# A change to a kernel

A Trainium2 kernel in raw Bass. Each change is traced through the code before it is run; then its result is given, and at the end why.

## The inputs

From the reference program:

~~~python
D_MODEL = 1024
BATCH = 1
SEQ = 256
DEPTH = 1
CHUNK = 64
N_META = 16
Q_BLOCK = 128
ROPE_THETA = 10000.0
NORM_EPS = 1e-6
NEG_INF = -1e30
FOX_HEADS = 8
FOX_HEAD_DIM = 64
DSA_HEADS = 8
Q_RANK = 256
KV_RANK = 128
QK_NOPE_DIM = 64
QK_ROPE_DIM = 32
V_HEAD_DIM = 64
IDX_HEADS = 4
IDX_HEAD_DIM = 64
IDX_ROPE_DIM = 32
IDX_TOPK_MAX = 256
N_EXPERTS = 32
TOP_K = 4
D_EXPERT = D_MODEL
SWIGLU_ALPHA = 1.702
SWIGLU_LIMIT = 7.0
EXPERT_BLOCK = 128
FOX_WIDTH = FOX_HEADS * FOX_HEAD_DIM
DSA_WIDTH = DSA_HEADS * V_HEAD_DIM
IN_SPLITS = (FOX_WIDTH, FOX_WIDTH, FOX_WIDTH, FOX_HEADS, Q_RANK, KV_RANK, QK_ROPE_DIM, IDX_HEAD_DIM, IDX_HEADS, D_MODEL, D_MODEL)
D_IN = sum(IN_SPLITS)
kernel_name = 'hybrid_fox_dsa_moe_meta_layer'
_drawn_inputs = setup_inputs
def setup_inputs(seed: int = 0) -> dict:
    key = jax.random.key(seed)
    ks = jax.random.split(key, 24)
    f32 = jnp.float32
    L = DEPTH
    def nrm(k, shape, scale):
        return jax.random.normal(k, shape, f32) * scale
    def gain(k, shape):
        return 1.0 + 0.02 * jax.random.normal(k, shape, f32)
    return {
        'x': nrm(ks[0], (BATCH, SEQ, D_MODEL), 1.0),
        'meta_tokens': nrm(ks[1], (N_META, D_MODEL), 1.0),
        'norm_mix_g': gain(ks[2], (L, D_MODEL)),
        'w_in': nrm(ks[3], (L, D_MODEL, D_IN), D_MODEL ** -0.5),
        'b_forget': nrm(ks[4], (L, FOX_HEADS), 0.1),
        'q_norm_g': gain(ks[5], (L, Q_RANK)),
        'w_uq': nrm(ks[6], (L, Q_RANK, DSA_HEADS * (QK_NOPE_DIM + QK_ROPE_DIM)), Q_RANK ** -0.5),
        'kv_norm_g': gain(ks[7], (L, KV_RANK)),
        'w_uk': nrm(ks[8], (L, DSA_HEADS, QK_NOPE_DIM, KV_RANK), KV_RANK ** -0.5),
        'w_uv': nrm(ks[9], (L, DSA_HEADS, KV_RANK, V_HEAD_DIM), KV_RANK ** -0.5),
        'w_qidx': nrm(ks[10], (L, Q_RANK, IDX_HEADS * IDX_HEAD_DIM), Q_RANK ** -0.5),
        'kidx_ln_g': gain(ks[11], (L, IDX_HEAD_DIM)),
        'kidx_ln_b': nrm(ks[12], (L, IDX_HEAD_DIM), 0.02),
        'w_branch_a': nrm(ks[13], (L, FOX_WIDTH, D_MODEL), FOX_WIDTH ** -0.5),
        'w_branch_b': nrm(ks[14], (L, DSA_WIDTH, D_MODEL), DSA_WIDTH ** -0.5),
        'w_out': nrm(ks[15], (L, D_MODEL, D_MODEL), D_MODEL ** -0.5),
        'norm_ffn_g': gain(ks[16], (L, D_MODEL)),
        'w_router': nrm(ks[17], (L, D_MODEL, N_EXPERTS), D_MODEL ** -0.5),
        'b_router': nrm(ks[18], (L, N_EXPERTS), 0.01),
        'w_gate_up': nrm(ks[19], (L, N_EXPERTS, D_MODEL, 2 * D_EXPERT), D_MODEL ** -0.5),
        'b_gate_up': nrm(ks[20], (L, N_EXPERTS, 2 * D_EXPERT), 0.01),
        'w_down': nrm(ks[21], (L, N_EXPERTS, D_EXPERT, D_MODEL), D_EXPERT ** -0.5),
        'b_down': nrm(ks[22], (L, N_EXPERTS, D_MODEL), 0.01),
        'norm_final_g': gain(ks[23], (D_MODEL,)),
    }
def setup_inputs(seed=0):
    import zlib
    import numpy as np
    out = dict(_drawn_inputs(seed))
    spreads = {}
    factors = {'kv_norm_g': 3.241, 'b_gate_up': 8.0, 'b_down': 8.0, 'norm_final_g': 2.904}
    for name, (base, spread) in spreads.items():
        noise = np.random.default_rng([zlib.crc32(name.encode()), seed]).standard_normal(out[name].shape)
        drawn = base * np.exp(spread * noise) if base else spread * noise
        out[name] = jnp.asarray(drawn.astype(out[name].dtype))
    for name, factor in factors.items():
        out[name] = (out[name] * factor).astype(out[name].dtype)
    return out
~~~

## The kernel

This version passes the check below. Parts that the changes do not touch are left out, as marked.

~~~python
import concourse.bass as bass
from concourse import mybir
from contextlib import ExitStack
P = 128
D = 1024
SEQ = 256
META = 16
KEYS = META + SEQ
CH = D // P
HEADS = 8
HD = 64
NOPE, ROPE = 64, 32
QK = NOPE + ROPE
QRANK, KVRANK = 256, 128
IH, ID = 4, 64
TOPK_SEL = 64
EXPERTS, TOPK = 32, 4
ARENA = 31800
CAP = 64
PAIRS = EXPERTS // 2
RCOLS = EXPERTS + 2
EPS = 1e-6
NEG = -1e30
RANK0 = 1000.0
TAKEN = -3e38
C_QA, C_KA, C_VA, C_MID = 0, 512, 1024, 1536
MID = 8 + QRANK + KVRANK + ROPE + ID + IH
C_GA = C_MID + MID
C_GB = C_GA + D
D_IN = C_GB + D
M_F, M_CQ, M_CKV, M_KR, M_KI, M_IW = 0, 8, 264, 392, 424, 488
TILES = [(P, META), (P, META + P), (META, 0)]
WIDTH = [META + P, META + 2 * P]
K_ID, K_LT, K_ONE, K_FM, K_CM, K_IOTA, K_COS, K_SIN = 0, 128, 256, 384, 656, 928, 992, 1040
K_THR = 1088
KCOLS = 1092
SLOT = 2048
NSLOT = 8
MIX_LOADS = 24
GU_ROWS = 4
DN_ROWS = 2 * GU_ROWS
EWIDTH = GU_ROWS * 2 * D
ESLOT = 2 * NSLOT * SLOT // EWIDTH
GU_LOADS = CH // GU_ROWS
EXPERT_LOADS = GU_LOADS + 1
PASS_LOADS = EXPERTS * EXPERT_LOADS
PASS_USES = PASS_LOADS // ESLOT
QUARTERS = 4
QWIDTH = EWIDTH // QUARTERS
UNROLL = 2
TURN_LOADS = 2 * UNROLL * EXPERT_LOADS
TURN_USES = TURN_LOADS // ESLOT
TURNS = PAIRS // UNROLL
KEPT = D // 2 // P
REFILL_END = 3 * ESLOT
LOAD_TURNS = (PASS_LOADS - ESLOT - REFILL_END) // TURN_LOADS
BIAS_TURN = 3
LAST_READ = [("mid", 2)] * 2 + [("ka", 1), ("ka", 3), ("qa", 1), ("qa", 3)] + [("va", 2)] * 2 \
    + [("gate", 2 * m + 1) for m in range(8)] + [("ba", 3)] * 2 + [("bb", 3)] * 2 \
    + [None] * 2 + [("out", 1, 1)] * 2
V_MIX, V_FFN, V_Q, V_KV, V_ROWS = 0, 8, 16, 18, 19
LATENT = 32
# ... lines 63 to 91 left out
def attention_items():
    return [(b, t, 2 * pair + u) for b in range(2) for pair in range(HEADS // 2) for u in range(2) for t in range(2)]
WARM_UP = 3
ROT = 6
def build(nc, x, meta, w_in, b_forget, w_uq, w_uk, w_uv, w_qidx, kln_g, kln_b, w_a, w_b, w_out,
# ... lines 97 to 99 left out
    ALU, ACT, AX = mybir.AluOpType, mybir.ActivationFunctionType, mybir.AxisListType
    JOBS = mixer_jobs()
    JOB = {name: n for n, name in enumerate(JOBS)}
    ITEMS = attention_items()
    ctx = ExitStack()
    with ctx:
        def sb(name, cols, dt=f32):
            return ctx.enter_context(nc.sbuf_tensor(name, [P, cols], dt))
        def sem(name):
            return ctx.enter_context(nc.semaphore(name))
# ... lines 110 to 114 left out
        biasT = sb("biasT", 16 * EXPERTS)
# ... lines 116 to 127 left out
        arena = sb("arena", ARENA)
        at = [0]
        def take(n):
            at[0] += n
            assert at[0] <= ARENA, at[0]
            return arena[:, at[0] - n:at[0]]
# ... lines 134 to 147 left out
        logf = take(4 * 24)
        freed = at[0]
        gaS = take(CH * SEQ)
        gbS = take(CH * SEQ)
        oaT = take(4 * SEQ).rearrange("p (c k) -> p c k", c=4)
        obT = take(4 * SEQ).rearrange("p (c k) -> p c k", c=4)
        at[0] = tail = max(at[0], 15 * D)
        xnT = take(CH * KEYS).rearrange("p (c k) -> p c k", c=CH)
        qcat = take(HEADS * SEQ)
# ... lines 157 to 165 left out
        ukT = take(512)
        assert at[0] - tail >= NSLOT * SLOT
        more = arena[:, tail:tail + NSLOT * SLOT]
        rel = oaT.rearrange("p c k -> p (c k)")[:, 0:3 * KEYS]
        wq = gaS.rearrange("p (c n) -> p c n", c=2)
# ... lines 171 to 183 left out
        pT = [half[:, n * 640:(n + 1) * 640] for half in (pT, late) for n in range(2)]
        logf = logf.rearrange("p (a n) -> p a n", a=4)
        at[0] = 0
        hs = take(2 * D).rearrange("p (t n) -> p t n", t=2)
        gl = take(2 * D)
        hT = gl.rearrange("p (c k) -> p c k", c=CH)
        fin = gl.rearrange("p (t n) -> p t n", t=2)
        gl = gl[:, 0:D]
        xg = take(CH * P).rearrange("p (c j) -> p c j", c=CH)
        braw = arena[0:EXPERTS, at[0]:at[0] + 2 * D]
        spare = arena[:, at[0]:at[0] + D]
        glu, lin, sg, act = [take(512) for _ in range(4)]
        gfin = take(D)
        pick = take(2 * P).rearrange("p (t j) -> p t j", t=2)
        pickg = take(4 * P).rearrange("p (e t j) -> p e t j", e=2, t=2)
        gz = take(2 * EXPERTS).rearrange("p (t e) -> p t e", t=2)
        assert at[0] <= freed
        at[0] = freed
        bdn = take(D)[0:EXPERTS, :]
        yr = take(512)
        pickgT = take(2 * P)
        gT = take(2 * P)[0:EXPERTS, :]
        kept = take(KEPT * D)
        assert at[0] <= tail
        ident = kst[:, K_ID:K_ID + P]
        ltri = kst[:, K_LT:K_LT + P]
        ones = kst[:, K_ONE:K_ONE + P]
        fmask = kst[:, K_FM:K_FM + KEYS]
# ... lines 212 to 216 left out
        psum = ctx.enter_context(nc.psum_tensor("psum", [P, 8 * 512], f32))
        bank = [psum[:, n * 512:(n + 1) * 512] for n in range(8)]
        def banks(a, b):
            return psum[:, a * 512:b * 512]
        s_x = [sem(f"x_tile{t}_loaded") for t in range(3)]
        s_vec = sem("feature_vectors_loaded")
        s_vec2 = sem("latent_vectors_loaded")
        s_idn = sem("identity_loaded")
        s_kst = sem("constants_loaded")
        s_bias = sem("biases_loaded")
        s_mixw = sem("small_mixer_weights_loaded")
        s_btf = sem("biases_transposed")
        s_bT = sem("biases_in_sbuf")
        s_late = sem("late_vectors_loaded")
        s_wr = sem("router_loaded")
# ... lines 232 to 238 left out
        end_loaded = [[sem(f"quarter{q}_of_slot{n}_loaded_for_last_expert") for q in range(QUARTERS - 1)]
                      for n in range(ESLOT)]
        filled = [sem(f"bank{n}_filled") for n in range(ROT)]
        emptied = [sem(f"bank{n}_emptied") for n in range(ROT)]
        s_clear = sem("pool_cleared")
        s_ss = sem("x_squares_summed")
# ... lines 245 to 312 left out
        def job_bank(name):
            return bank[JOB[name] % ROT]
        def fill_begin(pe, name):
            n = JOB[name]
            if n >= ROT:
                pe.wait_ge(emptied[n % ROT], n // ROT)
        def fill_end(last, name):
            last.then_inc(filled[JOB[name] % ROT], 1)
        def wait_filled(eng, name):
            eng.wait_ge(filled[JOB[name] % ROT], JOB[name] // ROT + 1)
        def empty_end(last, name):
            last.then_inc(emptied[JOB[name] % ROT], 1)
        def wait_emptied(eng, name):
            eng.wait_ge(emptied[JOB[name] % ROT], JOB[name] // ROT + 1)
        def slot_done(eng, tb, o):
            idx = GU_LOADS + o
            eng.wait_ge(wide_used[idx % ESLOT], tb * (QUARTERS * TURN_USES) + QUARTERS * (idx // ESLOT + 1))
        def cols(first, n):
            return slice(first, first + n) if isinstance(first, int) else bass.ds(first, n)
        def strided(row, c, j):
            return row.rearrange("q (b p j) -> q b j p", p=P, j=j)[:, c // j, c % j, :]
        def slot(n):
            return ring[:, (n % NSLOT) * SLOT:(n % NSLOT + 1) * SLOT]
        def eslot(k):
            home, n = divmod(k % ESLOT, ESLOT // 2)
            return (ring if home else more)[:, n * EWIDTH:(n + 1) * EWIDTH]
        w_in_v = w_in[0].rearrange("(c p) n -> p c n", p=P)
        def load(sp, n, dst, src):
            if n >= NSLOT:
                wait_filled(sp, LAST_READ[n - NSLOT])
            sp.dma_start(dst, src).then_inc(slot_loaded[n % NSLOT], 16)
        def in_cols(sp, n, col, width):
            load(sp, n, slot(n)[:, 0:CH * width].rearrange("p (c n) -> p c n", c=CH),
                 w_in_v[:, :, col:col + width])
        def in_rows(sp, n, w, row):
            load(sp, n, slot(n).rearrange("p (k n) -> p k n", k=2),
                 w[0, row:row + 2 * P, :].rearrange("(k p) n -> p k n", p=P))
        def vector_rows(eng, dram, row, rows, loaded):
            eng.dma_start(vraw[row:row + rows, :], dram.rearrange("a (c p) -> (a c) p", p=P)).then_inc(loaded, 16)
        @block.sync
        def _(sp):
# ... lines 354 to 373 left out
            for k in range(4):
                in_rows(sp, 20 + k, w_out, 256 * k)
            def gate_up_rows(e, part):
                r = part * GU_ROWS * P
                return w_gu[0, cols(e, 1), r:r + GU_ROWS * P, :].rearrange("e (p j) n -> p (e j n)", j=GU_ROWS)
            def down_rows(e):
                return w_dn[0, cols(e, 1), :, :].rearrange("e (p j) n -> p (e j n)", j=DN_ROWS)
            def rows_of(idx_less, e0):
                m, part = divmod(idx_less, EXPERT_LOADS)
                return gate_up_rows(e0 + m, part) if part < GU_LOADS else down_rows(e0 + m - 1)
            def quarter_of(idx, rows, q, arrived):
                part = slice(q * QWIDTH, (q + 1) * QWIDTH)
                sp.dma_start(eslot(idx)[:, part], rows[:, part]).then_inc(arrived, 16)
            def slot_free(idx, base):
                sp.wait_ge(wide_used[idx % ESLOT], base + QUARTERS * (idx // ESLOT))
            def first_refill(base):
                for idx in range(ESLOT, REFILL_END):
                    for q in range(QUARTERS):
                        sp.wait_ge(wide_used[idx % ESLOT], base + QUARTERS * (idx // ESLOT - 1) + q + 1)
                        quarter_of(idx, rows_of(idx - GU_LOADS, 1), q,
                                   wide_loaded[idx % ESLOT] if q == QUARTERS - 1 else part_loaded[idx % ESLOT])
            def whole_load(idx, base, e0):
                slot_free(idx, base)
                sp.dma_start(eslot(idx), rows_of(idx - GU_LOADS, e0)).then_inc(wide_loaded[idx % ESLOT], 16)
            def last_loads(base):
                for idx in range(PASS_LOADS - ESLOT, PASS_LOADS):
                    if idx == PASS_LOADS - ESLOT:
                        whole_load(idx, base, 1)
                        continue
                    slot_free(idx, base)
                    rows = rows_of(idx - GU_LOADS, 1) if idx < PASS_LOADS - 1 else down_rows(EXPERTS - 1)
                    parts = QUARTERS if idx < PASS_LOADS - 1 else QUARTERS // 2
                    for q in range(parts):
                        quarter_of(idx, rows, q, wide_loaded[idx % ESLOT] if q == parts - 1 else end_loaded[idx % ESLOT][q])
# ... lines 408 to 421 left out
            def mixer_slots_free(first, last):
                for n in range(first, last):
                    job = LAST_READ[MIX_LOADS - NSLOT + n]
                    if job is None:
                        sp.wait_ge(s_half, 1)
                    else:
                        wait_filled(sp, job)
            def last_slot_ahead():
                half = EWIDTH // 2
                rows = gate_up_rows(1, 1)
                sp.dma_start(eslot(3)[:, 0:half], rows[:, 0:half]).then_inc(s_ahead, 16)
                return lambda: sp.dma_start(eslot(3)[:, half:EWIDTH], rows[:, half:EWIDTH]).then_inc(wide_loaded[3], 16)
            sp.wait_ge(s_pv, len(ITEMS) // 4)
            for idx in range(2):
# ... lines 436 to 438 left out
            sp.wait_ge(s_mg, 4)
            sp.dma_start(kept, down_rows(EXPERTS - 1)[:, EWIDTH // 2:EWIDTH]).then_inc(s_kept, 16)
            mixer_slots_free(4, 6)
            second_half = last_slot_ahead()
# ... lines 443 to 487 left out
        def _(sc):
# ... lines 489 to 499 left out
            def copy_out(name, dst, src):
                wait_filled(sc, name)
                empty_end(sc.activation(dst, src, ACT.Copy), name)
            def strips_out(name, dst, width):
                wait_filled(sc, name)
                for j in range(4):
                    ins = sc.activation(dst[0:META, 2, j * width:(j + 1) * width],
                                        job_bank(name)[32 * j:32 * j + META, 0:width], ACT.Copy)
                empty_end(ins, name)
# ... lines 509 to 531 left out
            def two_heads_out(name, dst, k, width):
                wait_filled(sc, name)
                sc.activation(dst[0:64, 2 * k, :], job_bank(name)[0:64, 0:width], ACT.Copy)
                empty_end(sc.activation(dst[0:64, 2 * k + 1, :], job_bank(name)[64:128, 0:width], ACT.Copy), name)
# ... lines 536 to 567 left out
            def output_tile(n):
                sc.wait_ge(s_pv, 2 * n + 2)
                dst = (oaT if n < 2 else obT)[:, 2 * (n % 2):2 * (n % 2) + 2, :]
                sc.activation(dst, bank[6 + n % 2].rearrange("p (c k) -> p c k", c=2), ACT.Copy).then_inc(s_on, 1)
            for i, (b, t, h) in enumerate(ITEMS):
                w = WIDTH[t]
# ... lines 574 to 578 left out
                              accum_out=rk[:, i:i + 1]).then_inc(s_exp, 1)
                if i % 2 == 1:
                    name = ("gate", i // 2)
                    dst = (gaS if i < 16 else gbS)[:, i // 2 % CH, :]
                    wait_filled(sc, name)
                    empty_end(sc.activation(dst, job_bank(name)[:, 0:SEQ], ACT.Sigmoid), name)
                if i % 8 == 3 and i > 8:
                    output_tile(i // 8 - 1)
            output_tile(3)
            sc.dma_start(braw, b_gu[0]).then_inc(s_bias, 16)
            sc.activation(st[:, 60:61], st[:, 61:62], ACT.Sqrt)
            for t in range(2):
                for n in range(2):
                    wait_emptied(sc, ("out", t, n))
                sc.activation(gfin, h1[:, t * D:(t + 1) * D], ACT.Square,
                              accum_out=st[:, 20 + t:21 + t]).then_inc(s_hss, 1)
                sc.wait_ge(s_hms, t + 1)
                sc.activation(st[:, 22 + t:23 + t], st[:, 22 + t:23 + t], ACT.Sqrt).then_inc(s_hsd, 1)
                sc.wait_ge(s_hri, t + 1)
                sc.activation(hs[:, t, :].rearrange("q (b j p) -> q b j p", p=P, j=GU_ROWS),
                              h1[:, t * D:(t + 1) * D].rearrange("q (b p j) -> q b j p", p=P, j=GU_ROWS),
                              ACT.Copy, scale=st[:, 22 + t:23 + t]).then_inc(s_hs, 1)
            sc.dma_start(bdn, b_dn[0]).then_inc(s_bdn, 16)
            sc.dma_start(gfin, norm_final_g.rearrange("(a n) -> a n", a=1).broadcast_to([P, D])).then_inc(s_gfin, 16)
            for t in range(2):
                sc.wait_ge(s_rmx, t + 1)
                sc.activation(rk[:, 64 + 32 * t:96 + 32 * t], rk[:, 32 * t:32 * t + 32], ACT.Exp,
                              bias=st[:, 24 + t:25 + t]).then_inc(s_rex, 1)
            sc.wait_ge(s_btf, 1)
            sc.activation(biasT[:], job_bank(("out", 1, 0)), ACT.Copy).then_inc(s_bT, 1)
            sc.wait_ge(s_np, 1)
            n_pass = sc.value_load(npi[0:1, 0:1], min_val=1, max_val=SEQ // CAP)
            def rows_out(tb, o, home):
                slot_done(sc, tb, o)
                sc.activation(gl.rearrange("q (b j p) -> q b j p", p=P, j=DN_ROWS),
                              banks(home, home + 2).rearrange("q (b p j) -> q b j p", p=P, j=DN_ROWS),
                              ACT.Copy).then_inc(s_gl, 1)
            def sigmoid(x):
                sc.wait_ge(s_glu, x + 1)
                sc.activation(sg, glu, ACT.Sigmoid, scale=1.702).then_inc(s_sig, 1)
            def pick_out(x, home):
                sc.wait_ge(s_pgf, x + 1)
                sc.activation(pickgT, bank[home][:, 0:2 * P], ACT.Copy).then_inc(s_pgt, 1)
            def down_out(tb, o):
                slot_done(sc, tb, o)
                sc.activation(yr, bank[1], ACT.Copy).then_inc(s_y, 1)
            def expert_pair(tb, u, last):
                a = tb * (2 * UNROLL) + 2 * u
# ... lines 627 to 631 left out
                    sigmoid(a + 1)
                down_out(tb, o + 2)
                if not last:
                    sigmoid(a + 1)
                    rows_out(tb, o + 4, 2)
                pick_out(a + 1, 0 if last else 7)
                down_out(tb, o + 3 if last else o + 5)
            with sc.Fori(0, n_pass) as b:
                rows_out(sc.snap(b * TURNS), -1, 6)
                with sc.Fori(0, BIAS_TURN) as j:
                    tb = sc.snap(b * TURNS + j)
                    for u in range(UNROLL):
                        expert_pair(tb, u, False)
                sc.wait_ge(s_gzf, b + 1)
                sc.activation(gT, bank[1][0:EXPERTS, 0:2 * P], ACT.Copy).then_inc(s_gT, 1)
                with sc.Fori(BIAS_TURN, TURNS - 1) as j:
                    tb = sc.snap(b * TURNS + j)
                    for u in range(UNROLL):
                        expert_pair(tb, u, False)
# ... lines 651 to 654 left out
            for t in range(2):
                sc.wait_ge(s_acc[t], n_pass * EXPERTS)
                sc.activation(spare, h1[:, t * D:(t + 1) * D], ACT.Square,
                              accum_out=st[:, 28 + t:29 + t]).then_inc(s_fss, 1)
# ... lines 659 to 663 left out
            for n in range(2):
                col = slice(n * 512, (n + 1) * 512)
                sc.activation(fin[:, 1, col], fin[:, 1, col], ACT.Copy, scale=st[:, 31:32]).then_inc(s_fin1, 1)
                sc.wait_ge(s_fin1, n + 1)
                sc.dma_start(out[0, P:2 * P, col], fin[:, 1, col]).then_inc(s_out, 16)
        @block.vector
        def _(dve):
            v = nc.vector
            chain = [0]
            def link(ins):
                chain[0] += 1
                ins.then_inc(s_dch, 1)
                dve.wait_ge(s_dch, chain[0])
            def scaled(dst, src, vec, cols):
                return v.tensor_tensor(dst, src, vec.unsqueeze(2).broadcast_to([P] + cols), ALU.mult)
            def rope4(dst1, dst2, x1, x2, c, s, tmp):
                a, b_, c_, d_ = tmp
                v.tensor_tensor(a, x1, c, ALU.mult)
                v.tensor_tensor(b_, x2, s, ALU.mult)
                v.tensor_tensor(c_, x1, s, ALU.mult)
                link(v.tensor_tensor(d_, x2, c, ALU.mult))
                v.tensor_tensor(dst1, a, b_, ALU.subtract)
                return v.tensor_tensor(dst2, c_, d_, ALU.add)
            def input_scale(t):
                rows = TILES[t][0]
                dve.wait_ge(s_ss, t + 1)
                v.tensor_scalar(st[:, 3 + t:4 + t], st[:, t:t + 1], 1.0 / D, EPS, ALU.mult, ALU.add).then_inc(s_ms, 1)
                dve.wait_ge(s_sd, t + 1)
                link(v.reciprocal(st[:, 3 + t:4 + t], st[:, 3 + t:4 + t]))
                src = h1[:, t * D:(t + 1) * D] if t < 2 else xs[0:META, 2 * D:3 * D]
                v.tensor_scalar(xs[0:rows, t * D:(t + 1) * D], src, st[0:rows, 3 + t:4 + t], None,
                                ALU.mult).then_inc(s_xs, 1)
            def input_features(t):
                rows, col = TILES[t]
                for n in range(2 if t < 2 else 1):
                    name = ("xT", t, n)
                    wait_filled(dve, name)
                    cs = 4 if t < 2 else CH
                    src = job_bank(name)[:, 0:cs * rows].rearrange("p (c k) -> p c k", c=cs)
                    empty_end(scaled(xnT[:, 4 * n:4 * n + cs, col:col + rows], src,
                                     vT[:, V_MIX + 4 * n:V_MIX + 4 * n + cs], [cs, rows]), name)
# ... lines 705 to 855 left out
            def pick_tile(t, col):
                return v.tensor_tensor(pick[:, t, :].rearrange("p (e j) -> p e j", e=2),
                                       iota.unsqueeze(1).broadcast_to([P, 2, CAP]),
                                       rk3[:, t, col].unsqueeze(2).broadcast_to([P, 2, CAP]), ALU.is_equal)
            def pick_pair(col):
                pick_tile(0, col)
                return pick_tile(1, col)
            def gathered(n):
                for k in range(2):
                    dve.wait_ge(s_gath, n * 2 + (k + 1))
                    scaled(xg[:, 4 * k:4 * k + 4, :], bank[k].rearrange("p (c j) -> p c j", c=4),
                           vT[:, V_FFN + 4 * k:V_FFN + 4 * k + 4], [4, P]).then_inc(s_xg, 1)
# ... lines 868 to 871 left out
            def add_projected(t, n):
                name = ("out", t, n)
                wait_filled(dve, name)
                dst = h1[:, t * D + 512 * n:t * D + 512 * (n + 1)]
                empty_end(v.tensor_tensor(dst, dst, job_bank(name), ALU.add), name)
            def features_out(t, n):
                name = ("hT", t, n)
                wait_filled(dve, name)
                src = job_bank(name).rearrange("p (c k) -> p c k", c=4)
                empty_end(scaled(hT[:, 4 * n:4 * n + 4, t * P:(t + 1) * P], src,
                                 vT[:, V_FFN + 4 * n:V_FFN + 4 * n + 4], [4, P]), name)
            def row_scale(t):
                dve.wait_ge(s_hss, t + 1)
                v.tensor_scalar(st[:, 22 + t:23 + t], st[:, 20 + t:21 + t], 1.0 / D, EPS, ALU.mult,
                                ALU.add).then_inc(s_hms, 1)
                dve.wait_ge(s_hsd, t + 1)
                v.reciprocal(st[:, 22 + t:23 + t], st[:, 22 + t:23 + t]).then_inc(s_hri, 1)
                dve.wait_ge(s_hri, t + 1)
            def choose(t):
                dve.wait_ge(s_rt, t + 1)
                link(v.scalar_tensor_tensor(lg[:, t, :], bank[7 - t][:, 0:EXPERTS], st[:, 22 + t:23 + t],
                                            brt[:], ALU.mult, ALU.add))
                m8 = top8[:, 8 * t:8 * t + 8]
                link(v.max(m8, lg[:, t, :]))
                v.tensor_scalar(st[:, 24 + t:25 + t], m8[:, 0:1], -1.0, None, ALU.mult).then_inc(s_rmx, 1)
                link(v.memset(m8[:, 4:8], 3e38))
                link(v.match_replace(wk[:, 32 * t:32 * t + 32], m8, lg[:, t, :], TAKEN))
                v.tensor_scalar(msk[:, 32 * t:32 * t + 32], wk[:, 32 * t:32 * t + 32], TAKEN / 2, None,
                                ALU.is_lt).then_inc(s_mask, 1)
                dve.wait_ge(s_mask, t + 1)
            def rank_tile(t):
                dve.wait_ge(s_rank, t + 1)
                v.scalar_tensor_tensor(rk3[:, t, 0:EXPERTS], bank[7][:, 64 + 32 * t:96 + 32 * t], RANK0,
                                       msk[:, 32 * t:32 * t + 32], ALU.add, ALU.mult).then_inc(s_rkt, 1)
                dve.wait_ge(s_rkt, t + 1)
                pick_tile(t, slice(0, 2)).then_inc(s_pick0, 1)
            add_projected(0, 0)
            add_projected(0, 1)
# ... lines 910 to 919 left out
            choose(1)
            rank_tile(1)
            link(v.tensor_reduce(st[:, 48:49], bank[7][:, 128:160], AX.X, ALU.max))
            link(v.tensor_tensor(st[:, 52:56], thr, st[:, 48:49].broadcast_to([P, SEQ // CAP]), ALU.is_lt))
            link(v.tensor_reduce(st[:, 49:50], st[:, 52:56], AX.X, ALU.add))
            v.tensor_copy(npi[:], st[:, 49:50]).then_inc(s_np, 1)
            link(v.tensor_scalar(rk3[:, :, EXPERTS:RCOLS], rk3[:, :, 0:2], -float(CAP), None, ALU.add))
            dve.wait_ge(s_np, 1)
            n_pass = dve.value_load(npi[0:1, 0:1], min_val=1, max_val=SEQ // CAP)
            dve.wait_ge(s_bT, 1)
            bias = biasT[:].rearrange("p (m e) -> p m e", e=EXPERTS)
            STEPS, GATE_STEPS = 3, 4
            TURN_STEPS = 2 * UNROLL * STEPS
            PASS_STEPS = GATE_STEPS + EXPERTS * STEPS + 1
            def gate_weights(mlink):
                dve.wait_ge(s_rex, 2)
                mlink(v.tensor_tensor(ex, ex, msk, ALU.mult))
                mlink(v.tensor_reduce(st[:, 26:28], ex.rearrange("p (t e) -> p t e", t=2), AX.X, ALU.add))
                mlink(v.reciprocal(st[:, 26:28], st[:, 26:28]))
                mlink(v.tensor_tensor(gt3, ex.rearrange("p (t e) -> p t e", t=2),
                                      st[:, 26:28].unsqueeze(2).broadcast_to([P, 2, EXPERTS]), ALU.mult))
                v.tensor_scalar(gz, gt3, st[:, 50:51], None, ALU.mult)
            def expert_steps(first):
                step = [0]
                def mlink(ins):
                    step[0] += 1
                    ins.then_inc(s_moe, 1)
                    dve.wait_ge(s_moe, first + step[0])
                return mlink
            def picks(mlink, g, pair):
                for e in range(2):
                    for t in range(2):
                        ins = v.tensor_tensor(pickg[:, e, t, :].rearrange("p (d j) -> p d j", d=2),
                                              pick[:, t, e * CAP:(e + 1) * CAP].unsqueeze(1).broadcast_to([P, 2, CAP]),
                                              gt3[:, t, cols(pair + e, 1)].unsqueeze(2).broadcast_to([P, 2, CAP]),
                                              ALU.mult)
                ins.then_inc(s_pkg, 1)
                dve.wait_ge(s_pkg, g + 1)
                pick_pair(cols(pair + 2, 2)).then_inc(s_pick, 1)
                dve.wait_ge(s_pick, g + 1)
            def clamped(mlink, x, e):
                rows = banks(4, 6).rearrange("p (m j) -> p m j", m=8)
                def with_bias(dst, src, m):
                    return v.tensor_tensor(dst.rearrange("p (m j) -> p m j", m=8), src,
                                           bias[:, m:m + 8, cols(e, 1)].broadcast_to([P, 8, CAP]), ALU.add)
                dve.wait_ge(s_tf, x + 1)
                mlink(with_bias(glu, rows[:, :, 0:CAP], 0))
                v.tensor_scalar(glu, glu, 7.0, None, ALU.min).then_inc(s_glu, 1)
                with_bias(lin, rows[:, :, CAP:2 * CAP], 8).then_inc(s_lin, 1)
                dve.wait_ge(s_lin, x + 1)
                mlink(v.tensor_scalar(lin, lin, 7.0, -7.0, ALU.min, ALU.max))
            def activated(mlink, x):
                dve.wait_ge(s_sig, x + 1)
                mlink(v.scalar_tensor_tensor(lin, lin, 1.0, glu, ALU.add, ALU.mult))
                v.tensor_tensor(act, lin, sg, ALU.mult).then_inc(s_act, 1)
            def add_rows(x):
                for t in range(2):
                    dve.wait_ge(s_sc, x * 2 + (t + 1))
                    half = h1[:, t * D:(t + 1) * D]
                    v.tensor_tensor(half, half, banks(4 + 2 * t, 6 + 2 * t), ALU.add).then_inc(s_acc[t], 1)
                for t in range(2):
                    dve.wait_ge(s_acc[t], x + 1)
# ... lines 982 to 992 left out
                add_rows(x)
                if not last:
                    gathered(g + 1)
                    clamped(mlink, x + 1, pair + 1)
                    activated(mlink, x + 1)
                add_rows(x + 1)
            with dve.Fori(0, n_pass) as b:
                gathered(b * PAIRS)
                mlink = expert_steps(dve.snap(b * PASS_STEPS))
                gate_weights(mlink)
                with dve.Fori(0, BIAS_TURN) as j:
                    tb = dve.snap(b * TURNS + j)
                    mlink = expert_steps(dve.snap(b * PASS_STEPS + j * TURN_STEPS + GATE_STEPS))
                    for u in range(UNROLL):
                        expert_pair(mlink, tb, u, j, False)
                for t in range(2):
                    dve.wait_ge(s_bm, b * 2 + (t + 1))
                    half = h1[:, t * D:(t + 1) * D]
                    v.tensor_tensor(half, half, banks(4 + 2 * t, 6 + 2 * t), ALU.add).then_inc(s_ba[t], 1)
                for t in range(2):
                    dve.wait_ge(s_ba[t], b + 1)
# ... lines 1014 to 1032 left out
            for n in range(2):
                col = slice(n * 512, (n + 1) * 512)
                v.scalar_tensor_tensor(fin[:, 0, col], h1[:, n * 512:(n + 1) * 512], st[:, 30:31], gfin[:, col],
                                       ALU.mult, ALU.mult).then_inc(s_fin, 1)
        @block.tensor
        def _(pe):
            mm = nc.tensor.matmul
            tr = nc.tensor.transpose
            def loaded(n):
                pe.wait_ge(slot_loaded[n % NSLOT], 16 * (n // NSLOT + 1))
            def used(last, n):
                last.then_inc(wide_used[n % ESLOT], 1)
            def win(n, width=256):
                return slot(n)[:, 0:CH * width].rearrange("p (c n) -> p c n", c=CH)
            pe.wait_ge(s_clear, 2)
            for _ in range(WARM_UP):
# ... lines 1049 to 1057 left out
            def input_rows(t):
                rows = TILES[t][0]
                pe.wait_ge(s_xs, t + 1)
                for n in range(2 if t < 2 else 1):
                    name = ("xT", t, n)
                    fill_begin(pe, name)
                    for c in range(4 if t < 2 else CH):
                        ins = tr(job_bank(name)[:, c * rows:(c + 1) * rows],
                                 xs[0:rows, t * D + (4 * n + c) * P:t * D + (4 * n + c + 1) * P],
                                 ident[0:rows, 0:rows])
                    fill_end(ins, name)
# ... lines 1069 to 1089 left out
            def meta_strips(name, width, weight):
                fill_begin(pe, name)
                chunks = CH if weight(0, 1) is not None else 1
                for c in range(chunks):
                    for j in range(4):
                        lhs = xnT[:, c, 0:META] if chunks > 1 else ckvT[:, 0:META]
                        ins = mm(job_bank(name)[32 * j:32 * j + META, 0:width], lhs, weight(j, c),
                                 start=c == 0, stop=c == chunks - 1)
                fill_end(ins, name)
# ... lines 1099 to 1106 left out
            def feature_major(name, s, k, cols, width):
                fill_begin(pe, name)
                loaded(s)
                for c in range(CH):
                    ins = mm(job_bank(name)[:, 0:width], win(s)[:, c, k * P:(k + 1) * P],
                             xnT[:, c, cols:cols + width], start=c == 0, stop=c == CH - 1)
                fill_end(ins, name)
# ... lines 1114 to 1147 left out
            FT = job_bank("FT")
# ... lines 1149 to 1173 left out
            def fox_values(t):
                name = ("va", t)
                rows, col = TILES[t]
                fill_begin(pe, name)
                for s in range(2):
                    loaded(6 + s)
                    for c in range(CH):
                        ins = mm(job_bank(name)[:, s * 256:(s + 1) * 256], xnT[:, c, col:col + rows],
                                 win(6 + s)[:, c, :], start=c == 0, stop=c == CH - 1)
                fill_end(ins, name)
# ... lines 1184 to 1236 left out
            def transposed(i):
                b, t, h = ITEMS[i]
                name = ("PT", i)
                fill_begin(pe, name)
                pe.wait_ge(s_pn, i + 1)
                for k in range(t + 1):
                    tr(job_bank(name)[:, k * P:(k + 1) * P], pr[:, i % 3, META + k * P:META + (k + 1) * P],
                       ident)
                fill_end(tr(job_bank(name)[0:META, 256:384], pr[:, i % 3, 0:META], ident), name)
# ... lines 1246 to 1302 left out
            def project(t, n, c0, c1):
                name = ("out", t, n)
                if c0 == 0:
                    fill_begin(pe, name)
                for c in range(c0, c1):
                    if t == 0 and n == 0 and c % 2 == 0:
                        pe.wait_ge(s_mg, c // 2 + 1)
                        loaded(20 + c // 2)
                    w = slot(20 + c // 2).rearrange("p (k n) -> p k n", k=2)[:, c % 2, :]
                    ins = mm(job_bank(name), gaS[:, c, t * P:(t + 1) * P], w[:, n * 512:(n + 1) * 512],
                             start=c == 0, stop=c == CH - 1)
                if c1 == CH:
                    fill_end(ins, name)
                return ins
            def residual_features(t, n):
                name = ("hT", t, n)
                fill_begin(pe, name)
                wait_emptied(pe, ("out", t, n))
                for c in range(4):
                    ins = tr(job_bank(name)[:, c * P:(c + 1) * P],
                             strided(h1[:, t * D:(t + 1) * D], 4 * n + c, GU_ROWS), ident)
                fill_end(ins, name)
            def route(t, n):
                wait_emptied(pe, ("hT", t, n))
                wrv = wr[:].rearrange("p (c e) -> p c e", c=CH)
                for c in range(4 * n, 4 * n + 4):
                    ins = mm(bank[7 - t][:, 0:EXPERTS], hT[:, c, t * P:(t + 1) * P], wrv[:, c, :],
                             start=c == 0, stop=c == CH - 1)
                if n == 1:
                    ins.then_inc(s_rt, 1)
            def gather(k):
                for c in range(4):
                    for t in range(2):
                        ins = mm(bank[k][:, c * P:(c + 1) * P], hs[:, t, (4 * k + c) * P:(4 * k + c + 1) * P],
                                 pick[:, t, :], start=t == 0, stop=t == 1)
                ins.then_inc(s_gath, 1)
            def gather_first(t, k):
                for c in range(4):
                    ins = mm(bank[k][:, c * P:(c + 1) * P], hs[:, t, (4 * k + c) * P:(4 * k + c + 1) * P],
                             pick[:, t, :], start=t == 0 and c == 0, stop=t == 1 and c == 3)
                if t == 1:
                    ins.then_inc(s_gath, 1)
# ... lines 1345 to 1352 left out
            project(1, 0, 4, 6)
            residual_features(0, 1)
            project(1, 0, 6, 8)
            project(1, 1, 4, 6)
            pe.wait_ge(s_wr, 16)
            route(0, 0)
            route(0, 1)
            residual_features(1, 0)
            project(1, 1, 6, 8)
            def bias_features(m0):
                for m in range(m0, m0 + 8):
                    h, c = divmod(m, CH)
                    ins = tr(job_bank(("out", 1, 0))[:, m * EXPERTS:(m + 1) * EXPERTS],
                             strided(braw[:, h * D:(h + 1) * D], c, DN_ROWS), ident[0:EXPERTS, 0:EXPERTS])
                return ins
            last_jobs = {JOB[name] % ROT: name for name in JOBS[-ROT:]}
            pe.wait_ge(s_bias, 16)
            wait_emptied(pe, ("out", 1, 0))
            bias_features(0)
            pe.wait_ge(s_mask, 1)
            mk = [rk[:, 192 + 32 * t:224 + 32 * t] for t in range(2)]
            rb = bank[7]
            mm(rb[:, 64:96], ltri, mk[0], start=True, stop=True)
            mm(rb[:, 96:160], ones, mk[0].unsqueeze(1).broadcast_to([P, 2, EXPERTS]), start=True,
               stop=False).then_inc(s_rank, 1)
            route(1, 0)
            residual_features(1, 1)
            pe.wait_ge(s_pick0, 1)
            pe.wait_ge(s_hs, 1)
            wait_emptied(pe, last_jobs[0])
            gather_first(0, 0)
            wait_emptied(pe, last_jobs[1])
            route(1, 1)
            gather_first(0, 1)
            pe.wait_ge(s_mask, 2)
            mm(rb[:, 96:128], ltri, mk[1], start=False, stop=False)
            mm(rb[:, 128:160], ones, mk[1], start=False, stop=True).then_inc(s_rank, 1)
            bias_features(8).then_inc(s_btf, 1)
            pe.wait_ge(s_pick0, 2)
            pe.wait_ge(s_hs, 2)
            gather_first(1, 0)
            pe.wait_ge(s_np, 1)
            n_pass = pe.value_load(npi[0:1, 0:1], min_val=1, max_val=SEQ // CAP)
            gather_first(1, 1)
            for n in range(2, ROT):
                wait_emptied(pe, last_jobs[n])
            def features(x):
                pe.wait_ge(s_gl, x + 1)
                for m in range(CH):
                    ins = tr(bank[4 + m // 4][:, (m % 4) * P:(m % 4 + 1) * P], gl[:, m * P:(m + 1) * P], ident)
                ins.then_inc(s_tf, 1)
            def arrived(tb, o):
                idx = GU_LOADS + o
                pe.wait_ge(wide_loaded[idx % ESLOT], tb * (16 * TURN_USES) + 16 * (idx // ESLOT + 1))
                if ESLOT <= idx < REFILL_END and parts[0] is not None:
                    pe.wait_ge(part_loaded[idx % ESLOT], parts[0] + 48 * (idx // ESLOT))
            def gate_up(tb, o, e, home, fresh, between):
                for c in range(CH):
                    k, j = divmod(c, GU_ROWS)
                    if c % 4 == 0 and fresh is not None:
                        pe.wait_ge(s_xg, fresh + (c // 4 + 1))
                    if j == 0:
                        arrived(tb, o + k)
                        if o + k == GU_LOADS - 1 and e == 1:
                            pe.wait_ge(s_ahead, ahead[0])
                    idx = GU_LOADS + o + k
                    for n in range(2):
                        for h in range(2):
                            ins = mm(bank[home + n][h * CAP:(h + 1) * CAP, :], xg[:, c, e * CAP:(e + 1) * CAP],
                                     eslot(idx)[:, (2 * j + h) * D + n * 512:(2 * j + h) * D + (n + 1) * 512],
                                     start=c == 0, stop=c == CH - 1)
                    used(ins, idx)
                    if c == 3 and between is not None:
                        between()
            def pick_rows(x, e, home=7):
                for t in range(2):
                    ins = tr(bank[home][:, t * P:(t + 1) * P], pickg[:, e, t, :], ident)
                ins.then_inc(s_pgf, 1)
            def down_chunk(c, w, first, last):
                for n in range(2):
                    ins = mm(bank[1][n * CAP:(n + 1) * CAP, :], act[:, c * CAP:(c + 1) * CAP],
                             w[:, n * 512:(n + 1) * 512], start=first, stop=last)
                return ins
            def down(tb, o, x):
                pe.wait_ge(s_act, x + 1)
                arrived(tb, o)
                idx = GU_LOADS + o
                for c in range(CH):
                    ins = down_chunk(c, eslot(idx)[:, c * D:(c + 1) * D], c == 0, c == CH - 1)
                    if c % 2 == 1:
                        used(ins, idx)
            def scatter(x):
                pe.wait_ge(s_pgt, x + 1)
                pe.wait_ge(s_y, x + 1)
                for t in range(2):
                    for n in range(2):
                        ins = mm(bank[4 + 2 * t + n], pickgT[n * CAP:(n + 1) * CAP, t * P:(t + 1) * P],
                                 yr[n * CAP:(n + 1) * CAP, :], start=True, stop=True)
                    ins.then_inc(s_sc, 1)
# ... lines 1452 to 1456 left out
                def first_features():
                    pe.wait_ge(s_pkg, g + 1)
                    features(x)
                def second_features():
                    pe.wait_ge(s_acc[0], x + 1)
                    features(x + 1)
# ... lines 1463 to 1475 left out
            def end_quarter(idx, q, b):
                n = idx % ESLOT
                parts = QUARTERS if n < ESLOT - 1 else QUARTERS // 2
                if q < parts - 1:
                    pe.wait_ge(end_loaded[n][q], b * 16 + 16)
                elif q == parts - 1:
                    pe.wait_ge(wide_loaded[n], b * (16 * PASS_USES) + 16 * PASS_USES)
            def last_pair(tb, b):
# ... lines 1484 to 1488 left out
                for c in range(CH):
# ... lines 1490 to 1493 left out
                    for n in range(2):
                        for h in range(2):
                            ins = mm(bank[2 + n][h * CAP:(h + 1) * CAP, :], xg[:, c, CAP:2 * CAP],
                                     eslot(idx)[:, (2 * j + h) * D + n * 512:(2 * j + h) * D + (n + 1) * 512],
                                     start=c == 0, stop=c == CH - 1)
# ... lines 1499 to 1521 left out
                    if c % 2 == 0:
                        end_quarter(idx, c // 2, b)
                    used(down_chunk(c, eslot(idx)[:, c * D:(c + 1) * D], False, c == KEPT - 1), idx)
                for t in range(2):
                    pe.wait_ge(s_acc[t], x + 1)
                scatter(x + 1)
                pe.wait_ge(s_pick, g + 1)
                gather(0)
                gather(1)
            pe.wait_ge(s_bT, 1)
            with pe.Fori(0, n_pass) as b:
                x = pe.snap(b * EXPERTS)
                ahead[0] = pe.snap(b * 16 + 16)
                fine = pe.snap(b * (48 * (REFILL_END // ESLOT - 1)))
                gate_up(pe.snap(b * TURNS), -GU_LOADS, 0, 6, x, None)
                parts[0] = fine
                with pe.Fori(0, BIAS_TURN) as j:
                    tb = pe.snap(b * TURNS + j)
                    for u in range(UNROLL):
                        expert_pair(tb, u)
                parts[0] = None
                for t in range(2):
                    ins = tr(bank[1][0:EXPERTS, t * P:(t + 1) * P], gz[:, t, :], ident)
                ins.then_inc(s_gzf, 1)
                pe.wait_ge(s_bdn, 16)
                for t in range(2):
                    pe.wait_ge(s_acc[t], x + 4 * BIAS_TURN)
                pe.wait_ge(s_gT, b + 1)
                for t in range(2):
                    for n in range(2):
                        ins = mm(bank[4 + 2 * t + n], gT[:, t * P:(t + 1) * P], bdn[:, n * 512:(n + 1) * 512],
                                 start=True, stop=True)
                    ins.then_inc(s_bm, 1)
# ... lines 1555 to 1561 left out
                for t in range(2):
                    pe.wait_ge(s_acc[t], x + EXPERTS)
                    pe.wait_ge(s_ba[t], b + 1)
_INS = ['x', 'meta_tokens', 'w_in', 'b_forget', 'w_uq', 'w_uk', 'w_uv', 'w_qidx', 'kidx_ln_g', 'kidx_ln_b',
# ... lines 1566 to 1579 left out
    for t, (rows, col) in enumerate(TILES):
# ... lines 1581 to 1584 left out
def kernel(**inputs):
# ... lines 1586 to 1591 left out
    for name in _INS:
        a = _np.ascontiguousarray(inputs[name])
        arrays[f"in_{name}"] = a
        aps[name] = nc.dram_tensor(f"in_{name}", a.shape, _mybir.dt.from_np(a.dtype), kind="ExternalInput").ap()
    consts = _constants(_np)
    arrays["consts"] = consts
    aps["consts"] = nc.dram_tensor("consts", consts.shape, _mybir.dt.float32, kind="ExternalInput").ap()
    out = nc.dram_tensor("out", (1, SEQ, D), _mybir.dt.float32, kind="ExternalOutput").ap()
# ... lines 1600 to 1607 left out
~~~

## The check

Each version is built for the chip and then run in the instruction-level simulator with its race detector on. The run must end, and the outputs must be finite and agree with the reference within bounds. A version can fail by a data race, a semaphore race, a deadlock, NaN or inf, wrong values, a read of memory that it has not written, or a refusal by the build. The simulator fills memory that was never written with NaN and refuses most reads of bytes that still belong to an earlier tile. The race detector takes semaphore waits and drains, with what follows from them, as order. Queue order serves between TensorE's matmuls and transposes, except in the row-tile case below; on another engine it does not order a compute instruction's write after an earlier compute instruction's read, whatever the distance. It also counts as data races, when nothing orders them, two engines on one PSUM bank and 32-partition quadrant, reads included; two matmuls from different row tiles of one tiling mode into one bank and quadrant; and two Pool instructions in which different Q7 cores both read or both write the same 16 partitions, the cores being counted from each operand's start partition. A wait on an engine's compute instruction covers its earlier compute instructions. Most reads of SBUF or PSUM bytes last written under another tensor's name are refused, padding included.

## Change 1, to the kernel above

~~~diff
--- before.py
+++ after.py
@@ -190,7 +190,6 @@
         fin = gl.rearrange("p (t n) -> p t n", t=2)
         gl = gl[:, 0:D]
         xg = take(CH * P).rearrange("p (c j) -> p c j", c=CH)
-        braw = arena[0:EXPERTS, at[0]:at[0] + 2 * D]
         spare = arena[:, at[0]:at[0] + D]
         glu, lin, sg, act = [take(512) for _ in range(4)]
         gfin = take(D)
@@ -199,7 +198,9 @@
         gz = take(2 * EXPERTS).rearrange("p (t e) -> p t e", t=2)
         assert at[0] <= freed
         at[0] = freed
-        bdn = take(D)[0:EXPERTS, :]
+        rows = take(D)
+        bdn = rows[0:EXPERTS, :]
+        braw = [rows[32 * n:32 * n + EXPERTS, :] for n in (1, 2)]
         yr = take(512)
         pickgT = take(2 * P)
         gT = take(2 * P)[0:EXPERTS, :]
@@ -585,7 +586,6 @@
                 if i % 8 == 3 and i > 8:
                     output_tile(i // 8 - 1)
             output_tile(3)
-            sc.dma_start(braw, b_gu[0]).then_inc(s_bias, 16)
             sc.activation(st[:, 60:61], st[:, 61:62], ACT.Sqrt)
             for t in range(2):
                 for n in range(2):
@@ -598,14 +598,14 @@
                 sc.activation(hs[:, t, :].rearrange("q (b j p) -> q b j p", p=P, j=GU_ROWS),
                               h1[:, t * D:(t + 1) * D].rearrange("q (b p j) -> q b j p", p=P, j=GU_ROWS),
                               ACT.Copy, scale=st[:, 22 + t:23 + t]).then_inc(s_hs, 1)
+            for n in range(2):
+                sc.dma_start(braw[n], b_gu[0, :, n * D:(n + 1) * D]).then_inc(s_bias, 16)
             sc.dma_start(bdn, b_dn[0]).then_inc(s_bdn, 16)
             sc.dma_start(gfin, norm_final_g.rearrange("(a n) -> a n", a=1).broadcast_to([P, D])).then_inc(s_gfin, 16)
             for t in range(2):
                 sc.wait_ge(s_rmx, t + 1)
                 sc.activation(rk[:, 64 + 32 * t:96 + 32 * t], rk[:, 32 * t:32 * t + 32], ACT.Exp,
                               bias=st[:, 24 + t:25 + t]).then_inc(s_rex, 1)
-            sc.wait_ge(s_btf, 1)
-            sc.activation(biasT[:], job_bank(("out", 1, 0)), ACT.Copy).then_inc(s_bT, 1)
             sc.wait_ge(s_np, 1)
             n_pass = sc.value_load(npi[0:1, 0:1], min_val=1, max_val=SEQ // CAP)
             def rows_out(tb, o, home):
@@ -638,6 +638,10 @@
                 down_out(tb, o + 3 if last else o + 5)
             with sc.Fori(0, n_pass) as b:
                 rows_out(sc.snap(b * TURNS), -1, 6)
+                sc.wait_ge(s_btf, b + 1)
+                sc.activation(biasT[:].rearrange("p (h n) -> p h n", h=2),
+                              banks(0, 2).rearrange("p (h n) -> p h n", h=2)[:, :, 0:CH * EXPERTS],
+                              ACT.Copy).then_inc(s_bT, 1)
                 with sc.Fori(0, BIAS_TURN) as j:
                     tb = sc.snap(b * TURNS + j)
                     for u in range(UNROLL):
@@ -926,18 +930,18 @@
             link(v.tensor_scalar(rk3[:, :, EXPERTS:RCOLS], rk3[:, :, 0:2], -float(CAP), None, ALU.add))
             dve.wait_ge(s_np, 1)
             n_pass = dve.value_load(npi[0:1, 0:1], min_val=1, max_val=SEQ // CAP)
-            dve.wait_ge(s_bT, 1)
             bias = biasT[:].rearrange("p (m e) -> p m e", e=EXPERTS)
             STEPS, GATE_STEPS = 3, 4
             TURN_STEPS = 2 * UNROLL * STEPS
             PASS_STEPS = GATE_STEPS + EXPERTS * STEPS + 1
-            def gate_weights(mlink):
+            def gate_weights(mlink, b):
                 dve.wait_ge(s_rex, 2)
                 mlink(v.tensor_tensor(ex, ex, msk, ALU.mult))
                 mlink(v.tensor_reduce(st[:, 26:28], ex.rearrange("p (t e) -> p t e", t=2), AX.X, ALU.add))
                 mlink(v.reciprocal(st[:, 26:28], st[:, 26:28]))
                 mlink(v.tensor_tensor(gt3, ex.rearrange("p (t e) -> p t e", t=2),
                                       st[:, 26:28].unsqueeze(2).broadcast_to([P, 2, EXPERTS]), ALU.mult))
+                dve.wait_ge(s_bT, b + 1)
                 v.tensor_scalar(gz, gt3, st[:, 50:51], None, ALU.mult)
             def expert_steps(first):
                 step = [0]
@@ -999,7 +1003,7 @@
             with dve.Fori(0, n_pass) as b:
                 gathered(b * PAIRS)
                 mlink = expert_steps(dve.snap(b * PASS_STEPS))
-                gate_weights(mlink)
+                gate_weights(mlink, b)
                 with dve.Fori(0, BIAS_TURN) as j:
                     tb = dve.snap(b * TURNS + j)
                     mlink = expert_steps(dve.snap(b * PASS_STEPS + j * TURN_STEPS + GATE_STEPS))
@@ -1359,16 +1363,14 @@
             route(0, 1)
             residual_features(1, 0)
             project(1, 1, 6, 8)
-            def bias_features(m0):
-                for m in range(m0, m0 + 8):
+            def bias_features():
+                for m in range(2 * CH):
                     h, c = divmod(m, CH)
-                    ins = tr(job_bank(("out", 1, 0))[:, m * EXPERTS:(m + 1) * EXPERTS],
-                             strided(braw[:, h * D:(h + 1) * D], c, DN_ROWS), ident[0:EXPERTS, 0:EXPERTS])
-                return ins
+                    part = slice(32 * (h + 1), 32 * (h + 1) + EXPERTS)
+                    ins = tr(bank[h][:, c * EXPERTS:(c + 1) * EXPERTS], strided(braw[h], c, DN_ROWS),
+                             ident[part, part])
+                ins.then_inc(s_btf, 1)
             last_jobs = {JOB[name] % ROT: name for name in JOBS[-ROT:]}
-            pe.wait_ge(s_bias, 16)
-            wait_emptied(pe, ("out", 1, 0))
-            bias_features(0)
             pe.wait_ge(s_mask, 1)
             mk = [rk[:, 192 + 32 * t:224 + 32 * t] for t in range(2)]
             rb = bank[7]
@@ -1387,7 +1389,6 @@
             pe.wait_ge(s_mask, 2)
             mm(rb[:, 96:128], ltri, mk[1], start=False, stop=False)
             mm(rb[:, 128:160], ones, mk[1], start=False, stop=True).then_inc(s_rank, 1)
-            bias_features(8).then_inc(s_btf, 1)
             pe.wait_ge(s_pick0, 2)
             pe.wait_ge(s_hs, 2)
             gather_first(1, 0)
@@ -1528,12 +1529,13 @@
                 pe.wait_ge(s_pick, g + 1)
                 gather(0)
                 gather(1)
-            pe.wait_ge(s_bT, 1)
             with pe.Fori(0, n_pass) as b:
                 x = pe.snap(b * EXPERTS)
                 ahead[0] = pe.snap(b * 16 + 16)
                 fine = pe.snap(b * (48 * (REFILL_END // ESLOT - 1)))
                 gate_up(pe.snap(b * TURNS), -GU_LOADS, 0, 6, x, None)
+                pe.wait_ge(s_bias, 32)
+                bias_features()
                 parts[0] = fine
                 with pe.Fori(0, BIAS_TURN) as j:
                     tb = pe.snap(b * TURNS + j)
~~~

### Trace

1. Hunks in order.
 - Arena: `braw` leaves the area over `glu, lin, sg, act`. `rows = take(D)` replaces the anonymous take; `bdn` is its partitions 0-31, `braw[0]` 32-63 and `braw[1]` 64-95.
 - Scalar: the early `braw` DMA goes. Two DMAs on `s_bias` come before the `bdn` DMA. The single `biasT` copy and its `s_btf` wait move into the pass loop, reading banks 0 and 1.
 - Vector: `wait_ge(s_bT, 1)` moves into `gate_weights(mlink, b)` as `b + 1`.
 - Tensor: `bias_features` writes banks 0 and 1 once per pass after the first `gate_up`. The early calls and the `s_bT` wait go.

2. Space and names. The take size is still D, so no later offset moves. The inner uses of `rows` shown (`rows = TILES[t][0]`, the parameter of `vector_rows`, `rows = banks(4, 6)...`) bind it locally. `spare` still starts at the same offset.

3. Who owned the new bytes? `at[0] = freed` is where `gaS` began, so `rows` covers `gaS` chunks 0-3. `project` reads them on TensorE. The scalar loop waits `wait_emptied(sc, ("out", t, n))` for all four t, n before the new DMAs. Each such increment comes from a vector add that waited for the final matmul of that job, so all reads of `gaS` precede the DMAs. `bdn` is on other partitions. `yr`, `pickgT`, `gT` and `kept` lie at later columns, so a second pass finds `braw` intact.

4. DMA counts. Each copy moves [32, 1024] and adds 16 to `s_bias`. TensorE waits for 32, the sum of both. The Trainium skill's DMA page warns that an intermediate count on a shared semaphore says nothing about which bytes landed; 32 is the full total here, so no partial mix meets it.

5. Transpose operands. For h = 0, `part` is 32:64; for h = 1 it is 64:96. `strided(braw[h], c, 8)` has shape [32, 128] with step 8; D = 1024 gives one block, so c = 0..7 selects j = c. `ident[part, part]` is a diagonal block, hence an identity, starting on the same partition as the data. Output is [128, 32] at column c*32, ending at column 256 of the bank. Start partitions 32 and 64 are legal row tiles by the skill's TensorE page. A nonzero start without an explicit tile position already occurs at `pickgT[n * CAP:...]` (64).

6. Do different row tiles meet in one bank? The h = 0 tile (32) writes only bank 0 and the h = 1 tile (64) only bank 1. The printed neighbours on these banks are gathers, `down_chunk` and the `gz` transposes, all with 128 contraction rows, so another tiling mode. The `gT` matmuls use row tile 0 with 32 rows but write banks 4-7. Mixer jobs with few rows are emptied and waited for before the loop.

7. Are banks 0 and 1 free of readers when `bias_features` starts? `gathered(b * PAIRS)` reads bank 0 and bank 1, adding one to `s_xg` each. Before pass b the count is 2*16*b = 32b = x. `gate_up(..., x, None)` waits x + 1 at c = 0 and x + 2 at c = 4. For b = 0 that is 1 and 2; for b = 1, 33 and 34. Both vector reads therefore finish before the first transpose.

8. Is the scalar copy finished before banks 0 and 1 are written again? Scalar waits `s_btf` at b + 1, copies, and adds to `s_bT`. Vector waits `s_bT` at b + 1 before `gz`, ahead of the first `picks`, whose increment is `s_pkg`. TensorE's `first_features` waits `s_pkg` at g + 1, so it follows the copy. The body of `expert_pair` on TensorE is left out in part. The printed uses there are features into banks 4-5, and `down` into bank 1 waits `s_act`, which follows `clamped` and hence `gate_weights`. A gather needs `s_pick`-governed picks, also later on Vector, though its exact line is unseen. No printed line writes these banks earlier.

9. Copy shape. Source is [128, 2, 256] out of two banks, destination `biasT` as [128, 2, 256]. Flat index is h*256 + c*32 + e = m*32 + e with m = 8h + c, which is what `bias[:, m:m + 8, e]` reads.

10. `biasT` across passes. First read is in `clamped`, after `s_bT` reaches b + 1. The rewrite in pass 1 follows `s_btf` = 2, which follows `s_xg` = 34 from Vector, issued after every `clamped` of pass 0. A wait on an engine's compute instruction covers its earlier compute instructions, so write after read is ordered.

11. Removed waits. `wait_emptied(pe, ("out", 1, 0))` is still inside `residual_features(1, 0)`, which runs earlier. The later `last_jobs` waits cover banks 0-5. Banks 6 and 7, written by the first `gate_up`, were last read by `choose` and the `thr` reduction, both before `s_np`, which TensorE waits for. Scalar's lost `s_btf` wait kept `sg` off the old `braw`; that overlap is gone. `rows_out` writing `gl` over `hT` waits `wide_used`, raised after `route(1, 1)` in TensorE order. Vector's `gathered` still waits `s_gath`, which follows TensorE's waits on `s_hs`; the exponentials are covered by `s_rex`.

12. Is there a cycle? TensorE needs `s_xg` (Vector, before `gate_weights`), then `s_bias`, then raises `s_btf`. Scalar needs `wide_used` from that same `gate_up`, then `s_btf`, then raises `s_bT`. Vector needs `s_rex` = 2, raised before Scalar's loop, then `s_bT`. The chain is linear.

13. Accumulation bits. The transposes may clear or set bits in banks 0 and 1, but the gather results were already evacuated. Later groups printed there begin with `start` (`gather` at t = 0; `down` at c == 0). `last_pair` is partly unseen.

14. Forecast: no fault was found. The riskiest new access is the scalar read of banks 0 and 1 against the next TensorE writes there; `dve.wait_ge(s_bT, b + 1)` ahead of `picks`, with TensorE's `pe.wait_ge(s_pkg, g + 1)`, closes it. What remains is the unseen part of `expert_pair`. The version should pass.

Verdict before the run: it passes the check (chance of passing: 86 in 100).

### Result

The version passed the check. It also gave the right result on a Trainium2 chip.

## Why change 1 passed

A near version failed with a data race:

~~~text
PsumBankConflict: PSUM bank conflict (core 0): PE WRITE(psum) and the earlier PE WRITE(psum) both use PSUM bank 1, partitions 0-31, and nothing orders them: the earlier instruction is PE instruction #774 and engine PE is only synchronized with PE instructions through #734. PSUM collision: two Tensor Engine matmuls from different row tiles (stationary operands at SBUF partitions 32 and 64, tiling mode 32x128) write the same PSUM bank quadrant (partitions 0-127 and 0-127) without ordering. The PE array runs different row tiles of one tiling mode concurrently; on trn2 this is NRT error 1004 (PSUM_COLLISION) at 4 or more fp32 columns per matmul and silently wrong sums at 1-2 columns.
[cut]
~~~

From that version to this one:

~~~diff
--- before.py
+++ after.py
@@ -640,5 +640,7 @@
                 rows_out(sc.snap(b * TURNS), -1, 6)
                 sc.wait_ge(s_btf, b + 1)
-                sc.activation(biasT[:], bank[1], ACT.Copy).then_inc(s_bT, 1)
+                sc.activation(biasT[:].rearrange("p (h n) -> p h n", h=2),
+                              banks(0, 2).rearrange("p (h n) -> p h n", h=2)[:, :, 0:CH * EXPERTS],
+                              ACT.Copy).then_inc(s_bT, 1)
                 with sc.Fori(0, BIAS_TURN) as j:
                     tb = sc.snap(b * TURNS + j)
@@ -933,5 +935,5 @@
             TURN_STEPS = 2 * UNROLL * STEPS
             PASS_STEPS = GATE_STEPS + EXPERTS * STEPS + 1
-            def gate_weights(mlink):
+            def gate_weights(mlink, b):
                 dve.wait_ge(s_rex, 2)
                 mlink(v.tensor_tensor(ex, ex, msk, ALU.mult))
@@ -940,4 +942,5 @@
                 mlink(v.tensor_tensor(gt3, ex.rearrange("p (t e) -> p t e", t=2),
                                       st[:, 26:28].unsqueeze(2).broadcast_to([P, 2, EXPERTS]), ALU.mult))
+                dve.wait_ge(s_bT, b + 1)
                 v.tensor_scalar(gz, gt3, st[:, 50:51], None, ALU.mult)
             def expert_steps(first):
@@ -1001,6 +1004,5 @@
                 gathered(b * PAIRS)
                 mlink = expert_steps(dve.snap(b * PASS_STEPS))
-                gate_weights(mlink)
-                dve.wait_ge(s_bT, b + 1)
+                gate_weights(mlink, b)
                 with dve.Fori(0, BIAS_TURN) as j:
                     tb = dve.snap(b * TURNS + j)
@@ -1366,5 +1368,5 @@
                     h, c = divmod(m, CH)
                     part = slice(32 * (h + 1), 32 * (h + 1) + EXPERTS)
-                    ins = tr(bank[1][:, m * EXPERTS:(m + 1) * EXPERTS], strided(braw[h], c, DN_ROWS),
+                    ins = tr(bank[h][:, c * EXPERTS:(c + 1) * EXPERTS], strided(braw[h], c, DN_ROWS),
                              ident[part, part])
                 ins.then_inc(s_btf, 1)
@@ -1536,5 +1538,4 @@
                 bias_features()
                 parts[0] = fine
-                pe.wait_ge(s_bT, b + 1)
                 with pe.Fori(0, BIAS_TURN) as j:
                     tb = pe.snap(b * TURNS + j)
~~~

The place where this change could most easily break is the pair of transposed halves. `braw[0]` lies on partitions 32-63 and `braw[1]` on 64-95, so the transposes for h = 0 and h = 1 run from different row tiles with no wait between them. Queue order on TensorE does not serve across row tiles of one tiling mode that write one bank and quadrant; the message and the check state this, and the Trainium skill's PSUM page says the same.

The line that keeps it right is `ins = tr(bank[h][:, c * EXPERTS:(c + 1) * EXPERTS], strided(braw[h], c, DN_ROWS),`: row tile 32 writes only bank 0, row tile 64 only bank 1. The near version wrote `bank[1][:, m * EXPERTS:(m + 1) * EXPERTS]` for all sixteen m. Its message names exactly that: stationary operands at partitions 32 and 64, tiling mode 32x128, both writing bank 1. The 1004 error it cites is a chip hazard by the skill page too; that version's chip run is not shown.

The split made the scalar copy gather 256 columns from each of two banks. The next TensorE writers stay behind that copy through `dve.wait_ge(s_bT, b + 1)` in `gate_weights`, which precedes the picks and so `s_pkg`. That this suffices without the direct TensorE wait rests partly on `expert_pair`, which is partly left out; the run passed.

The trace in hindsight. The forecast was right. Step 6 decided it: the two row tiles write different banks. Step 14 ranks the copy against later TensorE writes as the riskiest access, while the near version failed at step 6's place.

Step 6's list, "The printed neighbours on these banks are gathers, `down_chunk` and the `gz` transposes, all with 128 contraction rows", is incomplete: `pick_out(a + 1, 0 if last else 7)` shows that in the last pair the transposes of `pickg` go into bank 0 as well. They too have 128 contraction rows, so the conclusion stands. The mixer jobs, which step 6 treats apart, are emptied before the loop, as it says.

The counts recompute: `s_xg` waits 1, 2, 33, 34; `s_bias` 32; index h*256 + c*32 + e.

Steps 8 and 13 rested on left-out parts of `expert_pair` and `last_pair`; the pass settles those doubts for the checker.

To carry over. When operands of transposes or matmuls are moved to different 32-partition groups, check which PSUM bank and quadrant each row tile writes: keep row tiles of one tiling mode off a common bank and quadrant or order them, since TensorE queue order does not serve there. Then recheck that every reader of the split result covers both banks.
